# Later waits for the attention branch stores, and reordered start-up work in the state-scan and output-projection stages

A Trainium2 kernel in raw Bass, reviewed for correctness before it was run.

## The reference

~~~python
import math
import jax, jax.numpy as jnp
from jax import lax
import numpy as np
D_MODEL = 1024
BATCH = 1
SEQ = 2048
DEPTH = 1
DEC_BATCH = 1
DEC_SEQ = 64
PAST_LEN = 2048
CHUNK = 64
WINDOW = 128
WIN_CHUNKS = WINDOW // CHUNK
SWA_ROWS = min(WINDOW, PAST_LEN)
HEAD_DIM = 64
N_HEADS_A = D_MODEL // HEAD_DIM
N_KV_A = N_HEADS_A // 4
Q_PER_KV = N_HEADS_A // N_KV_A
D_ATTN = N_HEADS_A * HEAD_DIM
D_KV = N_KV_A * HEAD_DIM
D_SSD = D_MODEL
SSD_HEAD_DIM = 64
N_HEADS_B = D_SSD // SSD_HEAD_DIM
N_GROUPS = 2
HEADS_PER_GROUP = N_HEADS_B // N_GROUPS
D_STATE = 128
CONV_W = 4
D_CONV = D_SSD + 2 * N_GROUPS * D_STATE
SSD_CHUNK = 64
N_BUCKETS = 32
MAX_DISTANCE = 128
EPS = 1e-6
NEG_INF = -1e30
SPLITS = (D_ATTN, D_KV, D_KV, D_ATTN, D_CONV, D_SSD, N_HEADS_B, D_MODEL, D_MODEL)
D_IN = 2 * D_ATTN + 2 * D_KV + D_CONV + D_SSD + N_HEADS_B + 2 * D_MODEL
kernel_name = 'hybrid_swa_sink_ssd_streaming_step'
def split_points(sizes):
    pts, acc = [], 0
    for s in sizes[:-1]:
        acc += s
        pts.append(acc)
    return pts
def rmsnorm(x, w):
    xf = x.astype(jnp.float32)
    y = xf * lax.rsqrt(jnp.mean(xf * xf, axis=-1, keepdims=True) + EPS)
    return (y * w.astype(jnp.float32)).astype(x.dtype)
def t5_bucket(rel):
    nb = N_BUCKETS // 2
    max_exact = nb // 2
    ret = jnp.where(rel > 0, nb, 0)
    n = jnp.abs(rel)
    nf = jnp.maximum(n, 1).astype(jnp.float32)
    large = max_exact + (jnp.log(nf / max_exact) / math.log(MAX_DISTANCE / max_exact) * (nb - max_exact)).astype(jnp.int32)
    large = jnp.minimum(large, nb - 1)
    return ret + jnp.where(n < max_exact, n, large)
def rel_bias(table, rel):
    b = table.astype(jnp.float32)[t5_bucket(rel)]
    return jnp.moveaxis(b, -1, 0).reshape(N_KV_A, Q_PER_KV, rel.shape[0], rel.shape[1])
def sink_attention(q, k, v, bias, mask, sinks):
    s = jnp.einsum('bnlgrd,bnmgd->bngrlm', q, k).astype(jnp.float32) * (HEAD_DIM ** -0.5)
    s = jnp.where(mask[None, :, None, None], s + bias, NEG_INF)
    sink = sinks.astype(jnp.float32).reshape(1, 1, N_KV_A, Q_PER_KV, 1, 1)
    mx = jnp.maximum(jnp.max(s, axis=-1, keepdims=True), sink)
    p = jnp.exp(s - mx)
    p = p / (jnp.sum(p, axis=-1, keepdims=True) + jnp.exp(sink - mx))
    return jnp.einsum('bngrlm,bnmgd->bnlgrd', p.astype(v.dtype), v)
def swa_prompt(q, k, v, rel_table, sinks):
    bsz, T = q.shape[:2]
    n = T // CHUNK
    qb = q.reshape(bsz, n, CHUNK, N_KV_A, Q_PER_KV, HEAD_DIM)
    def band(t):
        tb = t.reshape(bsz, n, CHUNK, N_KV_A, HEAD_DIM)
        tp = jnp.pad(tb, ((0, 0), (WIN_CHUNKS - 1, 0), (0, 0), (0, 0), (0, 0)))
        return jnp.concatenate([tp[:, i:i + n] for i in range(WIN_CHUNKS)], axis=2)
    kb, vb = band(k), band(v)
    kpos = jnp.arange(WIN_CHUNKS * CHUNK)
    qpos = (WIN_CHUNKS - 1) * CHUNK + jnp.arange(CHUNK)
    bias = rel_bias(rel_table, kpos[None, :] - qpos[:, None])
    blk = jnp.arange(n)[:, None] + (kpos // CHUNK)[None, :] - (WIN_CHUNKS - 1)
    mask = (blk >= 0)[:, None, :]
    o = sink_attention(qb, kb, vb, bias, mask, sinks)
    return o.reshape(bsz, T, D_ATTN)
def swa_sample(q, k, v, cache_k, cache_v, rel_table, sinks):
    bsz, S = q.shape[:2]
    rc = cache_k.shape[1]
    kk = jnp.concatenate([cache_k.astype(k.dtype), k], axis=1)[:, None]
    vv = jnp.concatenate([cache_v.astype(v.dtype), v], axis=1)[:, None]
    qb = q.reshape(bsz, 1, S, N_KV_A, Q_PER_KV, HEAD_DIM)
    qpos = jnp.arange(S)
    kpos = jnp.arange(rc + S) - rc
    qc = jnp.floor_divide(qpos, CHUNK)[:, None]
    kc = jnp.floor_divide(kpos, CHUNK)[None, :]
    mask = ((kc <= qc) & (kc > qc - WIN_CHUNKS))[None]
    bias = rel_bias(rel_table, kpos[None, :] - qpos[:, None])
    o = sink_attention(qb, kk, vv, bias, mask, sinks)
    return o.reshape(bsz, S, D_ATTN)
def causal_conv(xpad, w, b):
    T = xpad.shape[1] - (CONV_W - 1)
    out = b + xpad[:, 0:T] * w[0]
    for i in range(1, CONV_W):
        out = out + xpad[:, i:i + T] * w[i]
    return jax.nn.silu(out)
def ssd_scan(x, dt, a, bm, cm, h0):
    bsz, T = x.shape[:2]
    L = min(SSD_CHUNK, T)
    nc = T // L
    x = x.astype(jnp.float32).reshape(bsz, nc, L, N_GROUPS, HEADS_PER_GROUP, SSD_HEAD_DIM)
    dt = dt.reshape(bsz, nc, L, N_GROUPS, HEADS_PER_GROUP)
    bm = bm.astype(jnp.float32).reshape(bsz, nc, L, N_GROUPS, D_STATE)
    cm = cm.astype(jnp.float32).reshape(bsz, nc, L, N_GROUPS, D_STATE)
    acs = jnp.cumsum(dt * a, axis=2)
    causal = jnp.tril(jnp.ones((L, L), bool))[:, :, None, None]
    seg = acs[:, :, :, None] - acs[:, :, None, :]
    decay = jnp.exp(jnp.where(causal, seg, NEG_INF))
    xdt = x * dt[..., None]
    w = jnp.einsum('bcign,bcjgn->bcijg', cm, bm)[..., None] * decay
    y = jnp.einsum('bcijgh,bcjghp->bcighp', w, xdt)
    decay_end = jnp.exp(acs[:, :, -1:] - acs)
    states = jnp.einsum('bcjgn,bcjghp->bcghpn', bm, xdt * decay_end[..., None])
    chunk_decay = jnp.exp(acs[:, :, -1])
    def step(h, inp):
        s, d = inp
        return h * d[..., None, None] + s, h
    h_last, h_in = lax.scan(step, h0, (jnp.moveaxis(states, 1, 0), jnp.moveaxis(chunk_decay, 1, 0)))
    h_in = jnp.moveaxis(h_in, 0, 1)
    y = y + jnp.einsum('bcign,bcghpn->bcighp', cm, h_in) * jnp.exp(acs)[..., None]
    return y.reshape(bsz, T, N_GROUPS, HEADS_PER_GROUP, SSD_HEAD_DIM), h_last
def mixer_layer(x, rel_table, lw, past):
    (norm_w, w_in, q_norm_w, k_norm_w, sinks, conv_w, conv_b, dt_bias, a_log,
     d_skip, ssd_norm_w, w_o_attn, w_o_ssd, w_out) = lw
    bsz, T, _ = x.shape
    h = rmsnorm(x, norm_w)
    q, k, v, z_a, xbc, z_b, dt_raw, g_a, g_b = jnp.split(h @ w_in, split_points(SPLITS), axis=-1)
    q = rmsnorm(q.reshape(bsz, T, N_HEADS_A, HEAD_DIM), q_norm_w)
    k = rmsnorm(k.reshape(bsz, T, N_KV_A, HEAD_DIM), k_norm_w)
    v = v.reshape(bsz, T, N_KV_A, HEAD_DIM)
    if past is None:
        attn = swa_prompt(q, k, v, rel_table, sinks)
        k_all, v_all = k, v
        xpad = jnp.pad(xbc, ((0, 0), (CONV_W - 1, 0), (0, 0)))
        h0 = jnp.zeros((bsz, N_GROUPS, HEADS_PER_GROUP, SSD_HEAD_DIM, D_STATE), jnp.float32)
        rows = SWA_ROWS
    else:
        cache_k, cache_v, conv_state, ssm_state = past
        attn = swa_sample(q, k, v, cache_k, cache_v, rel_table, sinks)
        k_all = jnp.concatenate([cache_k.astype(k.dtype), k], axis=1)
        v_all = jnp.concatenate([cache_v.astype(v.dtype), v], axis=1)
        xpad = jnp.concatenate([conv_state.astype(xbc.dtype), xbc], axis=1)
        h0 = ssm_state.astype(jnp.float32).reshape(bsz, N_GROUPS, HEADS_PER_GROUP, SSD_HEAD_DIM, D_STATE)
        rows = cache_k.shape[1]
    new_k = k_all[:, -rows:]
    new_v = v_all[:, -rows:]
    new_conv = xpad[:, -(CONV_W - 1):]
    xbc = causal_conv(xpad, conv_w, conv_b)
    xs, bm, cm = jnp.split(xbc, [D_SSD, D_SSD + N_GROUPS * D_STATE], axis=-1)
    xs = xs.reshape(bsz, T, N_GROUPS, HEADS_PER_GROUP, SSD_HEAD_DIM)
    bm = bm.reshape(bsz, T, N_GROUPS, D_STATE)
    cm = cm.reshape(bsz, T, N_GROUPS, D_STATE)
    dt = jax.nn.softplus(dt_raw.astype(jnp.float32) + dt_bias.astype(jnp.float32)).reshape(bsz, T, N_GROUPS, HEADS_PER_GROUP)
    a = -jnp.exp(a_log.astype(jnp.float32)).reshape(N_GROUPS, HEADS_PER_GROUP)
    y, h_last = ssd_scan(xs, dt, a, bm, cm, h0)
    y = y + d_skip.astype(jnp.float32).reshape(N_GROUPS, HEADS_PER_GROUP, 1) * xs.astype(jnp.float32)
    y = y.reshape(bsz, T, D_SSD).astype(x.dtype) * jax.nn.silu(z_b)
    y = rmsnorm(y.reshape(bsz, T, N_GROUPS, D_SSD // N_GROUPS),
                ssd_norm_w.reshape(N_GROUPS, D_SSD // N_GROUPS)).reshape(bsz, T, D_SSD)
    o_a = (attn * jax.nn.silu(z_a)) @ w_o_attn
    o_b = y @ w_o_ssd
    merged = jax.nn.sigmoid(g_a) * o_a + jax.nn.sigmoid(g_b) * o_b
    x = x + (merged @ w_out).astype(x.dtype)
    return x, new_k, new_v, new_conv, h_last.reshape(bsz, N_HEADS_B, SSD_HEAD_DIM, D_STATE)
def setup_inputs(seed: int = 0) -> dict:
    key = jax.random.key(seed)
    ks = jax.random.split(key, 24)
    def nrm(k, shape, s=1.0):
        return s * jax.random.normal(k, shape, jnp.float32)
    dt0 = jnp.exp(jax.random.uniform(ks[14], (DEPTH, N_HEADS_B), jnp.float32, math.log(1e-3), math.log(1e-1)))
    return {
        'x_prompt': nrm(ks[0], (BATCH, SEQ, D_MODEL)),
        'x_sample': nrm(ks[1], (DEC_BATCH, DEC_SEQ, D_MODEL)),
        'cache_k': nrm(ks[2], (DEPTH, DEC_BATCH, SWA_ROWS, N_KV_A, HEAD_DIM)),
        'cache_v': nrm(ks[3], (DEPTH, DEC_BATCH, SWA_ROWS, N_KV_A, HEAD_DIM)),
        'state_conv': nrm(ks[4], (DEPTH, DEC_BATCH, CONV_W - 1, D_CONV)),
        'state_ssm': nrm(ks[5], (DEPTH, DEC_BATCH, N_HEADS_B, SSD_HEAD_DIM, D_STATE), 0.3),
        'rel_table': nrm(ks[6], (N_BUCKETS, N_HEADS_A), 0.5),
        'norm_w': 1.0 + nrm(ks[7], (DEPTH, D_MODEL), 0.1),
        'w_in': nrm(ks[8], (DEPTH, D_MODEL, D_IN), D_MODEL ** -0.5),
        'q_norm_w': 1.0 + nrm(ks[9], (DEPTH, HEAD_DIM), 0.1),
        'k_norm_w': 1.0 + nrm(ks[10], (DEPTH, HEAD_DIM), 0.1),
        'sinks': nrm(ks[11], (DEPTH, N_HEADS_A), 0.5),
        'conv_w': nrm(ks[12], (DEPTH, CONV_W, D_CONV), CONV_W ** -0.5),
        'conv_b': nrm(ks[13], (DEPTH, D_CONV), 0.02),
        'dt_bias': dt0 + jnp.log(-jnp.expm1(-dt0)),
        'a_log': jnp.log(jax.random.uniform(ks[15], (DEPTH, N_HEADS_B), jnp.float32, 1.0, 16.0)),
        'd_skip': 1.0 + nrm(ks[16], (DEPTH, N_HEADS_B), 0.1),
        'ssd_norm_w': 1.0 + nrm(ks[17], (DEPTH, D_SSD), 0.1),
        'w_o_attn': nrm(ks[18], (DEPTH, D_ATTN, D_MODEL), D_ATTN ** -0.5),
        'w_o_ssd': nrm(ks[19], (DEPTH, D_SSD, D_MODEL), D_SSD ** -0.5),
        'w_out': nrm(ks[20], (DEPTH, D_MODEL, D_MODEL), D_MODEL ** -0.5),
    }
def reference(x_prompt, x_sample, cache_k, cache_v, state_conv, state_ssm, rel_table, norm_w, w_in,
              q_norm_w, k_norm_w, sinks, conv_w, conv_b, dt_bias, a_log, d_skip, ssd_norm_w,
              w_o_attn, w_o_ssd, w_out):
    xp, xs = x_prompt, x_sample
    pk, pv, pc, ps = [], [], [], []
    sk, sv, sc, ss = [], [], [], []
    for l in range(DEPTH):
        lw = (norm_w[l], w_in[l], q_norm_w[l], k_norm_w[l], sinks[l], conv_w[l], conv_b[l], dt_bias[l],
              a_log[l], d_skip[l], ssd_norm_w[l], w_o_attn[l], w_o_ssd[l], w_out[l])
        xp, k1, v1, c1, s1 = mixer_layer(xp, rel_table, lw, None)
        pk.append(k1); pv.append(v1); pc.append(c1); ps.append(s1)
        xs, k2, v2, c2, s2 = mixer_layer(xs, rel_table, lw, (cache_k[l], cache_v[l], state_conv[l], state_ssm[l]))
        sk.append(k2); sv.append(v2); sc.append(c2); ss.append(s2)
    return (xp, xs, jnp.stack(pk), jnp.stack(pv), jnp.stack(pc), jnp.stack(ps),
            jnp.stack(sk), jnp.stack(sv), jnp.stack(sc), jnp.stack(ss))
_drawn_inputs = setup_inputs
def setup_inputs(seed=0):
    import zlib
    import numpy as np
    out = dict(_drawn_inputs(seed))
    spreads = {}
    factors = {'rel_table': 2.927, 'q_norm_w': 8.0, 'sinks': 64.0}
    for name, (base, spread) in spreads.items():
        noise = np.random.default_rng([zlib.crc32(name.encode()), seed]).standard_normal(out[name].shape)
        drawn = base * np.exp(spread * noise) if base else spread * noise
        out[name] = __import__('jax').numpy.asarray(drawn.astype(out[name].dtype))
    for name, factor in factors.items():
        out[name] = (out[name] * factor).astype(out[name].dtype)
    return out
~~~

## The kernel before

This version passed the check below.

Parts that the change does not touch are left out, as marked.

~~~python
from contextlib import ExitStack
import numpy as np
import concourse.bass as bass
from concourse import mybir
FP32 = mybir.dt.float32
F32R = mybir.dt.float32r
ALU = mybir.AluOpType
ACT = mybir.ActivationFunctionType
AX = mybir.AxisListType
P = 128
D = 1024
KT = D // P
SEQ = 2048
SAMPLE = 64
TOK = SEQ + SAMPLE
CHUNK = 64
HEAD = 64
NKV = 4
NH = 16
PAIRS = NH // 2
NSTATE = 128
NCONV = 1536
TAPS = 4
UNITS = 5
BLOCK = 424
BANK = 512
TILES = SEQ // P
EPS = 1e-6
NEG = -1e30
T_Q, T_K, T_V, T_ZA, T_XBC, T_ZB, T_DT, T_GA, T_GB = 0, 8, 10, 12, 20, 32, 40, 41, 49
NT = 57
NCT = NCONV // P
COL_DT = T_DT * P
COL_G = COL_DT + NH
# ... lines 35 to 46 left out
ARENA = 12256
PARTS = {
    "hraw": (0, 4 * 4 * 352), "xbuf": (5632, 3 * D), "q_keep": (8704, 352), "w_dt": (9056, KT * 32), "ident": (9312, P),
    "a_w0": (0, KT * 256), "a_w1": (2048, KT * 256), "a_w2": (9440, KT * 256), "a_k_raw": (4728, 2 * P), "a_v_raw": (4984, 2 * (P + CHUNK)),
    "a_q_sums": (5368, P), "a_kw": (5496, HEAD), "a_qw": (5560, HEAD), "a_sink": (5624, PAIRS),
    "a_bias": (5632, PAIRS * P), "a_q_diag": (6656, PAIRS * 2 * P),
# ... lines 53 to 55 left out
    "o_b11": (0, 4 * 512), "o_b12": (2048, 4 * 512), "o_b22": (4160, 4 * 512), "o_b21": (6208, 4 * 512),
    "o_rows": (8256, D), "part": (9440, 2 * 4 * 352), "s_feat0": (9440, 20 * P), "s_norm": (12000, KT), "s_d": (12008, KT),
    "o_rows1": (9440, D), "o_raw0": (10464, 4 * P), "o_raw1": (10976, 4 * P), "o_raw3": (11488, 4 * P),
}
# ... lines 60 to 63 left out
def project_inputs(nc, io):
    io.stack = ExitStack()
    io.arena = io.stack.enter_context(nc.sbuf_tensor("arena", [P, ARENA], FP32))
    io.sems = {n: nc.alloc_semaphore(name=n) for n in (
# ... lines 68 to 70 left out
    with ctx:
        def sb(name, shape, dt=FP32):
            return ctx.enter_context(nc.sbuf_tensor(name, shape, dt))
        def pb(name, shape):
            return ctx.enter_context(nc.psum_tensor(name, shape, FP32))
        def sem(name):
            io.first_semaphores.append(nc.alloc_semaphore(name=name))
            return io.first_semaphores[-1]
        PASSES, NB, XR = 3, 352, 88
        PW = 2 * NB
        XT = PW // XR
        NX = PASSES * XT
        PAIR_COUNT = 28
        PRODUCTS = 7
        ALL = PASSES * PAIR_COUNT
        NREL = io.bucket_onehot.shape[1]
        NTT = TILES + 1
        NTH = NTT * NH
        SPLIT = SEQ - (PASSES - 1) * PW
# ... lines 90 to 94 left out
        wl = sb("wl", [P, PRODUCTS, 4, P], F32R)
        w_raw = sb("w_raw", [P, 2, KT, 2 * P])
        ws = sb("ws", [P, 3, 4, P])
        row = sb("row", [P, 2, 2, PW])
# ... lines 99 to 101 left out
        xbuf = arena(io, "xbuf", "a n", a=3)
        norm_w = sb("norm_w", [P, KT])
        q_keep = arena(io, "q_keep")
        w_dt = arena(io, "w_dt", "k n", k=KT)
        dt_a = sb("dt_a", [P, NTT, NH])
        stat = sb("stat", [P, 4, 4])
# ... lines 108 to 128 left out
        BLK = 4 * NB
        t3, t2 = (xflat[:, i * BLK:(i + 1) * BLK].rearrange("p (k n) -> p k n", k=4) for i in range(2))
        h11, h12, h21, h22 = (hraw[:, i] for i in range(4))
        RIGHT = [h11, h21, t2, h11, h12, t3, h22]
# ... lines 133 to 187 left out
        Q_PAIRS, CONV_FIRST, CONV_PAIRS = 4, 6, 6
        PREP = [6, 8, 10, 12, 14, 16, 18, 20]
        DT_PAIR = 22
        TAIL_PAIR = 20
        TAIL_ROWS = 2 * H0 * NCT
        tail_rows = q_keep[0:TAIL_ROWS, 0:P]
        LAST = PAIR_COUNT - 1
        ORDER = [0, 1, 5, 2, 6, 3, 4]
        PLACE = [ORDER.index(j) for j in range(PRODUCTS)]
        COLUMN_PAIRS = [0, 1, 2, 3, 4, 5, 10, 6, 11, 7, 12, 8, 13, 9, 14, 16, 15, 17, 18, 19, *range(20, PAIR_COUNT)]
        FUNC = {"silu": ACT.Silu, "sigmoid": ACT.Sigmoid}
# ... lines 199 to 285 left out
        def _(sp):
# ... lines 287 to 298 left out
            def store(n):
# ... lines 300 to 304 left out
                T = tile_of(i)
# ... lines 306 to 316 left out
            def load_attention():
                E = io.sems
# ... lines 319 to 351 left out
            def load_attention_weights(q):
                sp.dma_start(arena(io, f"a_w{q}", "k n", k=KT),
                             io.w_o_attn.rearrange("(k p) n -> p k n", p=P)[:, :, q * 2 * P:(q + 1) * 2 * P])\
                    .then_inc(io.sems[f"a_w_loaded{q}"], 16)
# ... lines 356 to 630 left out
        def _(dve):
# ... lines 632 to 803 left out
            for n in range(ALL):
                p, i = divmod(n, PAIR_COUNT)
                turn = p + 1 < PASSES and i == LAST
                if n:
                    finish_pair(n - 1)
# ... lines 809 to 828 left out
                if kind_at(n - 1) == "query":
                    square_row(n - 1)
                if turn:
                    h_low(p + 1, 0)
                    last_right_sum(p + 1)
# ... lines 834 to 842 left out
                if kind_at(n - 1) == "conv":
                    taps(n - 1, 0)
                if turn:
                    for j in (1, 5):
                        h_low(p + 1, j)
# ... lines 848 to 864 left out
                low(n + 1, 3)
                if turn:
                    h_low(p + 1, 2)
            finish_pair(ALL - 1)
# ... lines 869 to 997 left out
def load_split_weights(w_dram, raw, w_hi, w_lo, loaded, hi_ready, lo_ready):
    QUARTER, SLOTS = D // 4, len(raw)
# ... lines 1000 to 1014 left out
def attend(nc, io):
    ctx = ExitStack()
    with ctx:
        def sb(name, shape, dt=FP32):
            return ctx.enter_context(nc.sbuf_tensor("a_" + name, shape, dt))
        def pb(name, shape):
            return ctx.enter_context(nc.psum_tensor("a_" + name, shape, FP32))
        def sem(name):
            return io.semaphores.enter_context(nc.semaphore("a_" + name))
        w_hi = sb("w_hi", [P, KT, D], F32R)
        w_lo = sb("w_lo", [P, KT, D], F32R)
        w_raw = [arena(io, f"a_w{q}", "k n", k=KT) for q in range(3)]
        q_diag = [arena(io, "a_q_diag", "t c n", t=PAIRS, c=2), sb("q_diag", [P, PAIRS, 2, P])[:, :, :, :]]
        q_sums = [arena(io, "a_q_sums"), sb("q_sums", [P, P])[:, :]]
# ... lines 1029 to 1064 left out
        o_ps = pb("o_ps", [P, 2, BANK])
        names = ("const setup_done sink_set w_hi_ready w_lo_ready "
                 "kr_ready k_copied k_squared k_summed k_mean k_rstd k_scaled_r k_norm_r k_twice_r kd_ready "
                 "k_win_ready k_carried vt_ready v_ready ssq_ready q_mean q_rstd scores scored nmax "
                 "exped rden_r probn pt_ready ptcopied pv_ready at_ready athi_ready atlo_ready proj_done "
                 "gt_ready gate_ready branch_ready cache_k_in stored_cache first_masked")
        S = {n: sem(n) for n in names.split()}
# ... lines 1072 to 1076 left out
        for n in ("s_tables_in", "s_acs_in", "s_first_state", "s_feat_in0", "s_norm_in"):
            io.sems[n] = io.semaphores.enter_context(nc.semaphore(n))
        z_in = [sem("z_in0"), sem("z_in1")]
        g_in = [sem("g_in0"), sem("g_in1")]
        branch_out = [sem("branch_out0"), sem("branch_out1")]
        load_w, high_w, low_w = load_split_weights(io.w_o_attn, w_raw, w_hi, w_lo, w_loaded,
                                                   S["w_hi_ready"], S["w_lo_ready"])
        NREL = io.bucket_onehot.shape[1]
        block = ctx.enter_context(nc.Block())
# ... lines 1086 to 1102 left out
        def _(sp):
# ... lines 1104 to 1138 left out
            def store(m, slot):
                t = TokenTile(m)
                sp.wait_ge(S["branch_ready"], 2 * m + 2)
                sp.dma_start(io.branch[bass.ds(t.col, t.n), :], branch[0:t.n, slot, :])\
                    .then_inc(branch_out[slot], 16)
            load_z(0, 0)
            load_kv(1, 1)
# ... lines 1146 to 1179 left out
            sp.dma_start(v_win[0:CHUNK, 0, 0, :], io.cache_v[P - CHUNK:P].rearrange("t h d -> t (h d)"))\
                .then_inc(S["cache_k_in"], 16)
            refill(TILES - 1, 1)
            sp.wait_ge(S["w_lo_ready"], 4)
            sp.dma_start(arena(io, "s_tables"), io.dt_tables[:, 0:4 * (TILES + 1) * NH])\
                .then_inc(io.sems["s_tables_in"], 16)
            sp.dma_start(arena(io, "s_acs_b", "h n", h=NH), io.acs_dram[:, 0:P].partition_broadcast(P))\
                .then_inc(io.sems["s_acs_in"], 16)
            sp.dma_start(arena(io, "s_xde", "k n", k=KT), io.state_ssm.rearrange("(k p) n -> p k n", p=P))\
                .then_inc(io.sems["s_first_state"], 16)
            sp.dma_start(arena(io, "s_feat0", "t n", t=20), io.proj[T_XBC:T_DT, :, 0:P].rearrange("t p n -> p t n"))\
                .then_inc(io.sems["s_feat_in0"], 16)
            with nc.allow_non_contiguous_dma(reason="one value a partition"):
                sp.dma_start(arena(io, "s_norm"), io.ssd_norm_w.rearrange("(k p) -> p k", p=P))\
                    .then_inc(io.sems["s_norm_in"], 16)
                for h in range(2):
                    sp.dma_start(arena(io, "s_d")[h * HEAD:(h + 1) * HEAD, :],
                                 io.d_skip.rearrange("(k h) -> h k", h=2)[h, :].partition_broadcast(HEAD))\
                        .then_inc(io.sems["s_norm_in"], 16)
            sp.wait_ge(S["v_ready"], TILES)
            sp.dma_start(io.new_v_prompt.rearrange("t h d -> t (h d)"), v_win[:, 1, 1, :])\
                .then_inc(S["stored_cache"], 16)
            sp.wait_ge(S["cache_k_in"], 32)
            sp.wait_ge(S["k_norm_r"], TILES + 1)
            sp.wait_ge(S["v_ready"], TILES + 1)
            sp.dma_start(io.new_k_sample, k_norm[:, :, :]).then_inc(S["stored_cache"], 16)
            sp.dma_start(io.new_v_sample.rearrange("t h d -> t (h d)"), v_win[:, 0, 0, :])\
                .then_inc(S["stored_cache"], 16)
            store(TILES - 1, 1)
            store(TILES, 0)
            sp.wait_ge(S["stored_cache"], 64)
            sp.wait_ge(branch_out[0], 16 * (TILES // 2 + 1))
            sp.wait_ge(branch_out[1], 16 * (TILES // 2))
        @block.gpsimd
        def _(pool):
            pool.memset(half[:, :], -0.5).then_inc(S["setup_done"], 1)
            pool.wait_ge(S["setup_done"], 1)
            def key_norms(m, slot):
                pool.wait_ge(S["k_mean"], m + 1)
                pool.tensor_tensor(k_stat[:, 2, :], k_stat[:, 1, :], half[:, 0:NKV], ALU.pow).then_inc(S["k_rstd"], 1)
            def query_norms(m, slot):
                pool.wait_ge(S["q_mean"], m + 1)
                pool.tensor_tensor(q_stat[:, slot, 1, :], q_stat[:, slot, 0, :], half[:, :], ALU.pow).then_inc(S["q_rstd"], 1)
            def normalise(m, g):
                t = TokenTile(m)
                pool.wait_ge(S["rden_r"], NKV * m + g + 1)
                after(pool, S["pt_ready"], NKV * m + g - 1)
                n = t.chunks
                r = rden[:, g, :].rearrange("p (a c) -> p a c", c=2)[:, :, 0:n]
                for a in range(2):
                    last = pool.tensor_tensor(prob_n[:, g % 2, a, 0:n, :], prob[:, g, a, 0:n, 0:P],
                                              spread(r[:, a, :], P), ALU.mult)
                last.then_inc(S["probn"], 1)
            def low(m, slot, g):
                t = TokenTile(m)
                pool.wait_ge(S["athi_ready"], NKV * m + g + 1)
                pool.tensor_tensor(at_lo[:, slot, 2 * g:2 * g + 2, 0:t.n], at[:, 2 * g:2 * g + 2, 0:t.n],
                                   at_hi[:, slot, 2 * g:2 * g + 2, 0:t.n].bitcast(FP32), ALU.subtract)\
                    .then_inc(S["atlo_ready"], 1)
            key_norms(0, 0)
            query_norms(0, 0)
            def step(m, slot):
                normalise(m, 0)
                if has_prev(m):
# ... lines 1244 to 1355 left out
        def _(dve):
# ... lines 1357 to 1436 left out
            def branches(m, slot):
                t = TokenTile(m)
                after(dve, branch_out[slot], arrived(m, slot) - 16)
                dve.wait_ge(S["proj_done"], m + 1)
                for h in range(2):
# ... lines 1442 to 1489 left out
        def _(pe):
# ... lines 1491 to 1515 left out
            def scores(m, slot, g):
# ... lines 1517 to 1527 left out
                mm.then_inc(S["scores"], 1)
            def turn(m, g):
                t = TokenTile(m)
                pe.wait_ge(S["probn"], NKV * m + g + 1)
# ... lines 1532 to 1562 left out
            def project(m, slot, ks):
                t = TokenTile(m)
                for k in ks:
# ... lines 1566 to 1569 left out
                    for h in range(2):
                        n = slice(h * BANK, (h + 1) * BANK)
                        mm = split_matmul(pe, o_ps[0:t.n, h, :], at_hi[:, slot, k, 0:t.n], at_lo[:, slot, k, 0:t.n],
                                          w_hi[:, k, n], w_lo[:, k, n], k == 0, k == KT - 1)
                if ks[-1] == KT - 1:
                    mm.then_inc(S["proj_done"], 1)
            keys_values(0, 0)
# ... lines 1577 to 1581 left out
            def step(m, slot):
# ... lines 1583 to 1586 left out
                if has_next(m):
                    keys_values(m + 1, 1 - slot)
                turn(m, 0)
                part(0, 1)
                values(m, slot, 0)
                turn(m, 1)
                scores(m, slot, 3)
                part(2)
# ... lines 1595 to 1598 left out
                if has_next(m):
                    keys_turned(m + 1, 1 - slot)
                turn(m, 2)
                part(4)
                values(m, slot, 2)
# ... lines 1604 to 1608 left out
                if has_prev(m):
                    gates(m - 1, 1 - slot, 1)
                turn(m, 3)
                if has_next(m):
                    scores(m + 1, 1 - slot, 1)
# ... lines 1614 to 1616 left out
                if not has_prev(m):
                    pe.wait_ge(S["w_lo_ready"], 4)
            steps(pe, step)
            gates(TILES, 0, 0)
            project(TILES, 0, range(KT))
            gates(TILES, 0, 1)
def scan_states(nc, io):
    ctx = ExitStack()
    with ctx:
        def sb(name, shape, dt=FP32):
            return ctx.enter_context(nc.sbuf_tensor("s_" + name, shape, dt))
        def pb(name, shape):
            return ctx.enter_context(nc.psum_tensor("s_" + name, shape, FP32))
        def sem(name):
            return io.semaphores.enter_context(nc.semaphore("s_" + name))
        G = 2
        GH = NH // G
        GF = GH * HEAD
        GT = GF // P
        NTT = TILES + 1
        NX = T_DT - T_XBC
        X0, B0, C0, Z0 = 0, KT, KT + G, NCT
        w_hi = sb("w_hi", [P, KT, D], F32R)
        w_lo = sb("w_lo", [P, KT, D], F32R)
        feat = [arena(io, "s_feat0", "t n", t=NX), sb("feat", [P, NX, P])[:, :, :]]
        gate_t = sb("gate_t", [P, 2, KT, P])
        branch = sb("branch", [P, D])
        acs_b = arena(io, "s_acs_b", "h n", h=NH)
# ... lines 1645 to 1649 left out
        state = sb("state", [P, 2, D])
        into = sb("into", [P, 2, KT, P])
        tmp = sb("tmp", [P, BANK])
        y_sum = sb("y_sum", [P, G, P])
        work = sb("work", [P, 3, D])
        yx, yg, y_sq = (work[:, i, :] for i in range(3))
        final = work[:, 0:2, :].rearrange("p a (h n) -> p (a h) n", h=2)
        y_hi = sb("y_hi", [P, 2, KT, P], F32R)
        y_lo = sb("y_lo", [P, 2, KT, P], F32R)
        rows = sb("rows", [P, 3, D])
        gate, merged = rows[:, 0, :], rows[:, 1:3, :]
        raw = [arena(io, "s_w_raw"), branch[:, :]] + [rows[:, i, :] for i in range(3)]
        raw.append(gate_t[:, 1, :, :].rearrange("p k n -> p (k n)"))
        RAWS = len(raw)
# ... lines 1664 to 1677 left out
        o_ps = pb("o_ps", [P, G, BANK])
        names = ("const filled w_hi_ready w_lo_ready "
                 "state_turned state_in0 "
                 "branch_in gb_ready gb_copied gm_ready x_ready segs exps_ready mix_ready xdt_ready xde_ready "
# ... lines 1682 to 1684 left out
        S = {n: sem(n) for n in names.split()}
        for n in ("tables_in", "acs_in", "first_state", "norm_in"):
            S[n] = io.sems["s_" + n]
        for n in ("o_w_loaded0", "o_w_loaded1", "o_w_loaded2", "o_rows_in0"):
            io.sems[n] = io.semaphores.enter_context(nc.semaphore(n))
# ... lines 1690 to 1709 left out
        def _(sp):
# ... lines 1711 to 1716 left out
            def load_g(m, slot):
                t = TokenTile(m)
                after(sp, S["gt_ready"], 2 * m - 2)
                sp.dma_start(gate_t[:, slot, :, 0:t.n],
                             io.proj[T_GB:T_GB + KT, :, bass.ds(t.col, t.n)].rearrange("t p n -> p t n"))\
                    .then_inc(g_in[slot], 16)
            def load_acs(m):
                t = TokenTile(m)
                after(sp, S["segs"], m)
                after(sp, S["into_ready"], m)
                sp.dma_start(acs_b[:, :, 0:t.n],
                             io.acs_dram[:, bass.ds(t.col, t.n)].partition_broadcast(P)).then_inc(S["acs_in"], 16)
            def load_branch(m):
                t = TokenTile(m)
                after(sp, S["merged_ready"], 2 * m)
                sp.dma_start(branch[0:t.n, :], io.branch[bass.ds(t.col, t.n), :]).then_inc(S["branch_in"], 16)
            def store(m, slot):
                t = TokenTile(m)
                sp.wait_ge(S["merged_ready"], 2 * m + 2)
                sp.dma_start(io.merged[bass.ds(t.col, t.n), :], merged[0:t.n, slot, :])\
                    .then_inc(merged_out[slot], 16)
            def load_w(q):
                if q >= RAWS:
                    sp.wait_ge(S["w_lo_ready"], q - RAWS + 1)
                sp.dma_start(raw[q % RAWS],
                             io.w_o_ssd[q * P:(q + 1) * P, :]).then_inc(w_loaded[q % RAWS], 16)
            for q in range(4):
                load_w(q)
            load_feat(1, 1)
            load_acs(1)
            for q in range(4, KT):
                load_w(q)
            load_g(0, 0)
            sp.wait_ge(S["w_lo_ready"], KT)
            load_branch(0)
            load_acs(2)
            load_g(1, 1)
            def refill(m, slot):
                if not (isinstance(m, int) and m == TILES):
                    load_feat(m + 1, 1 - slot)
                if has_prev(m, 2):
                    store(m - 2, slot)
                    load_branch(m - 1)
                if not (isinstance(m, int) and m + 2 > TILES):
                    load_acs(m + 2)
                if not (isinstance(m, int) and m == TILES):
                    load_g(m + 1, 1 - slot)
            refill(1, 1)
            refill(2, 0)
            with sp.Fori(0, (TILES - 6) // 2) as j:
                for s in range(2):
                    refill(2 * j + 3 + s, 1 - s)
            for m in range(TILES - 3, TILES):
                refill(m, m % 2)
            w_out = io.w_out.rearrange("(a k p) n -> a p k n", a=2, p=P)
            sp.wait_ge(S["segs"], TILES + 1)
            sp.wait_ge(S["into_ready"], TILES + 1)
            sp.dma_start(arena(io, "o_b11", "k n", k=4), w_out[0, :, :, 0:BANK]).then_inc(io.sems["o_w_loaded0"], 16)
            sp.wait_ge(S["w_lo_ready"], KT)
            sp.wait_ge(merged_out[0], 16)
            sp.dma_start(arena(io, "o_rows"), io.merged[0:P, :]).then_inc(io.sems["o_rows_in0"], 16)
            refill(TILES, 0)
            sp.wait_ge(S["intra_ready"], 2 * TILES)
            sp.dma_start(arena(io, "o_b21", "k n", k=4), w_out[1, :, :, 0:BANK]).then_inc(io.sems["o_w_loaded1"], 16)
            sp.wait_ge(S["intra_ready"], 2 * TILES + 2)
            sp.dma_start(arena(io, "o_b22", "k n", k=4), w_out[1, :, :, BANK:D]).then_inc(io.sems["o_w_loaded2"], 16)
            store(TILES - 1, 1)
            load_branch(TILES)
            store(TILES, 0)
            for i in range(4):
# ... lines 1787 to 1871 left out
        def _(act):
            def decays(m, slot):
                t = TokenTile(m)
                r = slice(0, t.n)
# ... lines 1876 to 1904 left out
            def gates(m, h):
                t = TokenTile(m)
                act.wait_ge(S["gt_ready"], 2 * m + h + 1)
                if isinstance(m, int) and m == 0 and h == 0:
                    act.wait_ge(S["w_lo_ready"], KT)
                after(act, S["gated_o"], 2 * m - 2 + h + 1)
                act.activation(gate[0:t.n, h * BANK:(h + 1) * BANK], t_ps[0:t.n, :], ACT.Copy)\
# ... lines 1912 to 1914 left out
                act.wait_ge(S["run_done"], 4 * m + 2 * h + 1)
                if h == 0:
                    act.wait_ge(S["rstd_ready"], m + 1)
                    after(act, merged_out[slot], arrived(m, slot) - 16)
                act.activation(merged[0:t.n, slot, h * BANK:(h + 1) * BANK], o_ps[0:t.n, 0, :], ACT.Copy,
                               scale=stat[0:t.n, 1, 0, 0:1]).then_inc(S["first_part"], 1)
            def high(m, slot, g):
                t = TokenTile(m)
                v = yg[:, g * GF:(g + 1) * GF].rearrange("p (k n) -> p k n", k=GT)[:, :, 0:t.n]
                act.wait_ge(S["yg_ready"], 2 * m + g + 1)
                after(act, S["run_done"], 4 * m - 4)
                act.activation(y_hi[:, slot, g * GT:(g + 1) * GT, 0:t.n], v, ACT.Copy).then_inc(S["yhi_ready"], 1)
                after(act, S["ysum_ready"], m)
                act.activation(y_sq[:, g * GF:(g + 1) * GF].rearrange("p (k n) -> p k n", k=GT)[:, :, 0:t.n], v,
                               ACT.Square).then_inc(S["ysq_ready"], 1)
            def high_w(q):
                act.wait_ge(w_loaded[q % RAWS], 16 * (q // RAWS + 1))
                act.activation(w_hi[:, q, :], raw[q % RAWS], ACT.Copy, scale=norm_w[:, q:q + 1])\
                    .then_inc(S["w_hi_ready"], 1)
            for i in range(2):
                act.wait_ge(S["state_turned"], i + 1)
                act.activation(state[:, 1, i * BANK:(i + 1) * BANK], (st_ps, i_ps)[i][:, :], ACT.Copy)\
                    .then_inc(S["state_in0"], 1)
            act.wait_ge(S["tables_in"], 16)
            decays(0, 0)
            rows_of_gb(0, 0)
            decays_into(0, 0)
            act.wait_ge(S["norm_in"], 48)
            def first_step():
                for q in range(4):
                    high_w(q)
                high(0, 0, 0)
                decays(1, 1)
                rows_of_gb(1, 1)
                high(0, 0, 1)
                high_w(4)
                high_w(5)
                decays_into(1, 1)
                high_w(6)
                high_w(7)
            def step(m, slot):
                if isinstance(m, int) and m == 0:
                    first_step()
                    return
                if has_next(m):
                    decays(m + 1, 1 - slot)
                    decays_into(m + 1, 1 - slot)
                gates(m - 1, 0)
                high(m, slot, 0)
                first_part(m - 1, 1 - slot, 0)
                if has_next(m):
                    rows_of_gb(m + 1, 1 - slot)
                high(m, slot, 1)
                first_part(m - 1, 1 - slot, 1)
                gates(m - 1, 1)
            steps(act, step)
            gates(TILES, 0)
            first_part(TILES, 0, 0)
            gates(TILES, 1)
            first_part(TILES, 0, 1)
        @block.vector
        def _(dve):
            def low_w(q):
                dve.wait_ge(S["w_hi_ready"], q + 1)
                dve.scalar_tensor_tensor(w_lo[:, q, :], raw[q % RAWS], norm_w[:, q:q + 1], w_hi[:, q, :].bitcast(FP32),
                                         ALU.mult, ALU.subtract).then_inc(S["w_lo_ready"], 1)
            dve.memset(state[:, 0, :], 0.0).then_inc(S["filled"], 1)
            dve.memset(ones[:, :], 1.0).then_inc(S["filled"], 1)
# ... lines 1983 to 1991 left out
            def mixed(m, slot, g):
# ... lines 1993 to 1997 left out
                dve.tensor_tensor(v, v, gm[r, g, 0:t.n].unsqueeze(1).to_broadcast([t.n, GH, t.n]), ALU.mult)\
                    .then_inc(S["mix_ready"], 1)
            def times_dt(m, slot, g):
                t = TokenTile(m)
                r = slice(0, t.n)
# ... lines 2003 to 2044 left out
            def merge(m, slot, h):
                t = TokenTile(m)
                v = merged[0:t.n, slot, h * BANK:(h + 1) * BANK]
                dve.wait_ge(S["run_done"], 4 * m + 2 * h + 2)
                dve.wait_ge(S["first_part"], 2 * m + h + 1)
                dve.scalar_tensor_tensor(v, o_ps[0:t.n, 1, :], stat[0:t.n, 1, 0, 1:2], v, ALU.mult, ALU.add)\
                    .then_inc(S["both"], 1)
                dve.wait_ge(S["both"], 2 * m + h + 1)
                dve.wait_ge(S["gate_ready"], 2 * m + h + 1)
                dve.tensor_tensor(v, v, gate[0:t.n, h * BANK:(h + 1) * BANK], ALU.mult).then_inc(S["gated_o"], 1)
            def means(m):
                t = TokenTile(m)
                dve.wait_ge(S["ss_ready"], m + 1)
                after(dve, S["rstd_ready"], m)
                dve.tensor_scalar(stat[0:t.n, 0, 0, :], st_ps[0:t.n, 0:G], 1.0 / GF, EPS, ALU.mult, ALU.add)\
                    .then_inc(S["mean_ready"], 1)
            times_dt(0, 0, 0)
            times_dt(0, 0, 1)
            dve.wait_ge(S["const"], 2)
            masked(0, 0)
            mixed(0, 0, 0)
            mixed(0, 0, 1)
            dve.wait_ge(S["norm_in"], 48)
            def first_step():
                inter(0, 0, 0)
                update(0, 0)
                skipped(0, 0, 0)
                low_w(0)
                inter(0, 0, 1)
                update(0, 1)
                skipped(0, 0, 1)
                for q in range(1, 4):
                    low_w(q)
                times_dt(1, 1, 0)
                masked(1, 1)
                mixed(1, 1, 0)
                times_dt(1, 1, 1)
                mixed(1, 1, 1)
                square_sums(0)
                for q in range(4, KT):
                    low_w(q)
            def step(m, slot):
                if isinstance(m, int) and m == 0:
                    first_step()
                    return
                inter(m, slot, 0)
                update(m, 0)
                skipped(m, slot, 0)
                if has_prev(m, 2):
                    merge(m - 2, slot, 1)
                means(m - 1)
                inter(m, slot, 1)
                update(m, 1)
                skipped(m, slot, 1)
                if has_next(m):
                    times_dt(m + 1, 1 - slot, 0)
                    masked(m + 1, 1 - slot)
                    mixed(m + 1, 1 - slot, 0)
                merge(m - 1, 1 - slot, 0)
                if has_next(m):
                    times_dt(m + 1, 1 - slot, 1)
                    mixed(m + 1, 1 - slot, 1)
                square_sums(m)
            steps(dve, step)
            merge(TILES - 1, 1, 1)
# ... lines 2110 to 2119 left out
        def _(pe):
# ... lines 2121 to 2186 left out
            def run(m, slot, h, g):
                t = TokenTile(m)
                pe.wait_ge(S["ylo_ready"], 2 * m + g + 1)
                if isinstance(m, int) and m == 0 and h == 0:
                    pe.wait_ge(S["w_lo_ready"], 4 * g + 4)
                if g == 0:
                    after(pe, S["first_part"], 2 * m + h)
# ... lines 2194 to 2240 left out
def project_out(nc, io):
    ctx = ExitStack()
    with ctx:
        def sb(name, shape, dt=FP32):
            return ctx.enter_context(nc.sbuf_tensor("o_" + name, shape, dt))
        def pb(name, shape):
            return ctx.enter_context(nc.psum_tensor("o_" + name, shape, FP32))
        def sem(name):
            return io.semaphores.enter_context(nc.semaphore("o_" + name))
        PLAIN = 4
        PAIRS_FROM, PAIRS_TO = PLAIN // 2, TILES // 2
        H = KT // 2
# ... lines 2253 to 2255 left out
        BANK_OF = [0, 1, 2, 0, 3, 4, 5]
# ... lines 2257 to 2269 left out
        o_ps = pb("o_ps", [P, 6, BANK])
        names = ("w_hi_ready w_lo_ready t_ready turned hi_ready lo_ready copied sums_ready pair_hi_ready "
                 "pair_lo_ready product_ready added")
        S = {n: sem(n) for n in names.split()}
# ... lines 2274 to 2279 left out
        RAW_ORDER = [W11, W21, W22, W12]
        SUM_ORDER = [WT1, WT3, WT2, WT4]
        RAW_OF = {W11: b11, W21: b21, W22: b22, W12: b12}
        SUM_OF = {WT1: b11, WT3: b12, WT2: b22, WT4: b21}
        LEFT_OF = {A11: raw[0], A12: raw[1], S4: s4, S2: s2, S1: s1, S3: s3, A22: raw[3]}
# ... lines 2285 to 2290 left out
        OUTPUTS = [[(0, 0)], [(0, 0)], [(0, 1)], [(0, 1), (1, 0), (1, 1)], [(0, 1), (1, 1)], [(1, 0), (1, 1)], [(1, 0)]]
# ... lines 2292 to 2425 left out
        def _(dve):
# ... lines 2427 to 2434 left out
            def low_w(i):
# ... lines 2436 to 2438 left out
                dve.tensor_tensor(w_lo[:, j], RAW_OF[j], w_hi[:, j].bitcast(FP32), ALU.subtract)\
                    .then_inc(S["w_lo_ready"], 1)
            def weight_sum(i):
                dve.wait_ge(S["w_lo_ready"], 4)
                after(dve, S["t_ready"], i)
                first = [b12, b22, b22, b21][i]
                second = [b11, b12, b11, b22][i]
                dve.tensor_tensor(SUM_OF[SUM_ORDER[i]], first, second, ALU.subtract).then_inc(S["t_ready"], 1)
            def low_t(i):
# ... lines 2448 to 2450 left out
                dve.tensor_tensor(w_lo[:, j], SUM_OF[j], w_hi[:, j].bitcast(FP32), ALU.subtract)\
                    .then_inc(S["w_lo_ready"], 1)
            def add(slot, h, bank, rows_used=P):
                v = xo[0:rows_used, slot, h * BANK:(h + 1) * BANK]
# ... lines 2455 to 2467 left out
            def pair_sums(n):
                if n == PAIRS_FROM:
                    dve.wait_ge(S["w_lo_ready"], 7)
                    dve.wait_ge(S["t_ready"], 4)
                else:
# ... lines 2473 to 2526 left out
                    if n + 1 < PAIRS_TO:
                        pair_low(n + 1, j)
                add_pair(n, 6)
            dve.wait_ge(x_in[TILES % 4], 16 * (TILES // 4 + 1))
            for h, (half, bank) in enumerate(((0, 0), (1, 0), (0, 1), (1, 2))):
                dve.wait_ge(S["product_ready"], product_at(PAIRS_TO, max(0, h - 1)))
                if h > 1:
                    dve.wait_ge(S["added"], added_at["tile", TILES, h - 2])
                add(TILES % 4, half, bank, SAMPLE)
        @block.tensor
        def _(pe):
            def turn(t):
                k = TokenTile(t)
                pe.wait_ge(rows_in[t % 2], 16 * (t // 2 + 1))
                for h in range(2):
                    if 0 < t <= PLAIN:
                        pe.wait_ge(S["lo_ready"], 2 * (t - 1) + h + 1)
                    elif t > PLAIN:
                        pe.wait_ge(S["copied"], 2 * (t - 1 - PLAIN) + h + 1)
                    for i in range(H):
                        f = (h * H + i) * P
                        mm = pe.transpose(t_ps[:, h, i * P:i * P + k.n], rows[t % 2][0:k.n, f:f + P], ident[0:k.n, 0:k.n])
                    mm.then_inc(S["turned"], 1)
            def multiply(bank, left, right, n, first, last, more=False):
                for i in range(H):
                    mm = split_matmul(pe, o_ps[0:n, bank, :], m_hi[:, left, i, 0:n], m_lo[:, left, i, 0:n],
                                      w_hi[:, right, i, :], w_lo[:, right, i, :], first and i == 0, last and i == H - 1,
                                      more)
                return mm
            turn(0)
            for t in range(PLAIN):
                turn(t + 1)
                pe.wait_ge(S["lo_ready"], 2 * t + 2)
                for h in range(2):
                    if t == 0:
                        pe.wait_ge(S["w_lo_ready"], 2 * h + 2)
                    else:
                        after(pe, S["added"], added_at.get(("tile", t - 2, h), 0))
                    a, b = left_slots(t)
                    bank = 2 * (t % 2) + h
                    multiply(bank, a, (W11, W12)[h], P, True, False)
                    multiply(bank, b, (W21, W22)[h], P, False, True).then_inc(S["product_ready"], 1)
                    if t == PLAIN - 1 and h == 0:
                        turn(PLAIN + 1)
            for n in range(PAIRS_FROM, PAIRS_TO):
                for j in range(7):
                    pe.wait_ge(S["pair_lo_ready"], pair_at(n, j))
                    if n == PAIRS_FROM:
                        pe.wait_ge(S["w_lo_ready"], [4, 4, 4, 7, 5, 6, 8][j])
                    if j == 3:
                        pe.wait_ge(S["added"], added_at["pair", n, 0])
                    elif n > PAIRS_FROM:
                        pe.wait_ge(S["added"], added_at["pair", n - 1, 3 if j == 0 else j])
                    elif BANK_OF[j] < 4:
                        pe.wait_ge(S["added"], added_at["tile", 2 + BANK_OF[j] // 2, BANK_OF[j] % 2])
                    multiply(BANK_OF[j], j, j, P, j != 3, True, j == 3).then_inc(S["product_ready"], 1)
                    if j == 2 and n + 1 < PAIRS_TO:
                        turn(2 * n + 2)
                    if j == 2 and n + 1 == PAIRS_TO:
                        turn(TILES)
                    if j == 3 and n + 1 < PAIRS_TO:
                        turn(2 * n + 3)
            pe.wait_ge(S["lo_ready"], 2 * PLAIN + 2)
            for j, (bank, parts) in enumerate(((0, [(0, W11)]), (1, [(1, W21)]), (2, [(0, WT1), (1, W22)]))):
                pe.wait_ge(S["added"], added_at["pair", PAIRS_TO - 1, 3 if j == 0 else j])
                for i, (left, right) in enumerate(parts):
                    mm = multiply(bank, left, right, SAMPLE, i == 0, i == len(parts) - 1)
                mm.then_inc(S["product_ready"], 1)
_INS = ["x_prompt", "x_sample", "cache_k", "cache_v", "state_conv", "state_ssm", "rel_table", "norm_w", "w_in",
        "q_norm_w", "k_norm_w", "sinks", "conv_w", "conv_b", "dt_bias", "a_log", "d_skip", "ssd_norm_w",
        "w_o_attn", "w_o_ssd", "w_out"]
_OUTS = [(1, SEQ, D), (1, SAMPLE, D), (1, 1, P, NKV, HEAD), (1, 1, P, NKV, HEAD), (1, 1, TAPS - 1, NCONV),
         (1, 1, NH, HEAD, NSTATE), (1, 1, P, NKV, HEAD), (1, 1, P, NKV, HEAD), (1, 1, TAPS - 1, NCONV),
# ... lines 2600 to 2610 left out
def build(nc, ins, outs):
# ... lines 2612 to 2631 left out
    def scratch(name, shape):
        return nc.dram_tensor(name, shape, FP32, kind="Internal").ap()
# ... lines 2634 to 2648 left out
def kernel(**inputs):
# ... lines 2650 to 2653 left out
    for name in _INS + ["bucket_onehot"]:
        a = bucket_onehot() if name == "bucket_onehot" else np.ascontiguousarray(inputs[name])
        arrays[f"in_{name}_dram"] = a
        ins[name] = nc.dram_tensor(f"in_{name}_dram", a.shape, mybir.dt.from_np(a.dtype), kind="ExternalInput").ap()
    outs = [nc.dram_tensor(f"out_{i}_dram", shape, FP32, kind="ExternalOutput").ap()
# ... lines 2659 to 2663 left out
~~~

## The change

The change removes idle time at the two stage boundaries. The attention stage no longer waits on its last branch stores. Their semaphores go to the scan stage, where SP waits just before loading the branch and ScalarE just before its first `high`. The scan start-up brings forward loads, decays and `times_dt` work that need not wait for all eight weight blocks. The output projection starts its first product on one weight block and transposes the second token tile while the next block is prepared.

~~~diff
--- before.py
+++ after.py
@@ -1207,10 +1207,9 @@
                 .then_inc(S["stored_cache"], 16)
             store(TILES - 1, 1)
             store(TILES, 0)
             sp.wait_ge(S["stored_cache"], 64)
-            sp.wait_ge(branch_out[0], 16 * (TILES // 2 + 1))
-            sp.wait_ge(branch_out[1], 16 * (TILES // 2))
+            io.branch_out = branch_out
         @block.gpsimd
         def _(pool):
             pool.memset(half[:, :], -0.5).then_inc(S["setup_done"], 1)
             pool.wait_ge(S["setup_done"], 1)
@@ -1746,12 +1745,14 @@
             load_acs(1)
             for q in range(4, KT):
                 load_w(q)
             load_g(0, 0)
-            sp.wait_ge(S["w_lo_ready"], KT)
-            load_branch(0)
             load_acs(2)
             load_g(1, 1)
+            sp.wait_ge(S["w_lo_ready"], KT)
+            sp.wait_ge(io.branch_out[0], 16 * (TILES // 2 + 1))
+            sp.wait_ge(io.branch_out[1], 16 * (TILES // 2))
+            load_branch(0)
             def refill(m, slot):
                 if not (isinstance(m, int) and m == TILES):
                     load_feat(m + 1, 1 - slot)
                 if has_prev(m, 2):
@@ -1942,10 +1943,12 @@
             act.wait_ge(S["norm_in"], 48)
             def first_step():
                 for q in range(4):
                     high_w(q)
+                decays(1, 1)
+                act.wait_ge(io.branch_out[0], 16 * (TILES // 2 + 1))
+                act.wait_ge(io.branch_out[1], 16 * (TILES // 2))
                 high(0, 0, 0)
-                decays(1, 1)
                 rows_of_gb(1, 1)
                 high(0, 0, 1)
                 high_w(4)
                 high_w(5)
@@ -2072,11 +2075,11 @@
                 low_w(0)
                 inter(0, 0, 1)
                 update(0, 1)
                 skipped(0, 0, 1)
+                times_dt(1, 1, 0)
                 for q in range(1, 4):
                     low_w(q)
-                times_dt(1, 1, 0)
                 masked(1, 1)
                 mixed(1, 1, 0)
                 times_dt(1, 1, 1)
                 mixed(1, 1, 1)
@@ -2554,18 +2557,22 @@
                                       more)
                 return mm
             turn(0)
             for t in range(PLAIN):
-                turn(t + 1)
+                if t:
+                    turn(t + 1)
                 pe.wait_ge(S["lo_ready"], 2 * t + 2)
                 for h in range(2):
-                    if t == 0:
-                        pe.wait_ge(S["w_lo_ready"], 2 * h + 2)
-                    else:
+                    if t:
                         after(pe, S["added"], added_at.get(("tile", t - 2, h), 0))
                     a, b = left_slots(t)
                     bank = 2 * (t % 2) + h
+                    if t == 0:
+                        pe.wait_ge(S["w_lo_ready"], (1, 4)[h])
                     multiply(bank, a, (W11, W12)[h], P, True, False)
+                    if t == 0 and h == 0:
+                        turn(1)
+                        pe.wait_ge(S["w_lo_ready"], 2)
                     multiply(bank, b, (W21, W22)[h], P, False, True).then_inc(S["product_ready"], 1)
                     if t == PLAIN - 1 and h == 0:
                         turn(PLAIN + 1)
             for n in range(PAIRS_FROM, PAIRS_TO):
~~~

## The check

The check is the build for the chip, then a run in the instruction-level simulator with its race detector on. The run must end, and the outputs must be finite and agree with the reference within bounds. The ways it can end:

A. it passes
B. a data race: two accesses to the same memory (SBUF, PSUM or DRAM) that nothing orders, a PSUM bank conflict among them
C. a semaphore race: a wait that different increments can meet, or an increment or clear that is not ordered with a wait and can change what the wait sees
D. deadlock or hang: instructions wait on each other for ever, whether the build finds the cycle, the simulator stops, or the run times out
E. NaN or inf turns up in an output or on the way
F. wrong values: finite, but they differ from the reference by more than the check allows
G. a read of memory that was never written or still holds another tile's data, or an access out of bounds
H. the build refuses the kernel: no space, an operand or instruction that the hardware rules do not allow, or a check of the builder such as low-precision accumulation
I. the chip stops the program with an error

## The review, before the run

**Scan stage, SP order (highest risk).** `load_acs(2)` and `load_g(1, 1)` used to follow `sp.wait_ge(S["w_lo_ready"], KT)`. They now precede it.

`load_g(1, 1)` writes `gate_t[:, 1]`. That memory is also a weight staging buffer: `raw.append(gate_t[:, 1, :, :].rearrange("p k n -> p (k n)"))`. The list is `s_w_raw`, `branch`, three `rows`, then `gate_t[:, 1]`, so `RAWS` is 6 and `raw[5]` is `gate_t[:, 1]`. Weight block 5 lands there. ScalarE reads it in `high_w(5)` and VectorE in `low_w(5)`.

Among the waits SP has passed by the time it issues `load_g(1, 1)` are:
- `load_w(6)` and `load_w(7)` wait for `w_lo_ready` >= 1 and >= 2. Neither reaches 6, the count that `low_w(5)` produces.
- `load_acs(2)` waits for `segs` and `into_ready` at 2. From the visible code, `into_ready` appears to come from ScalarE's `decays_into(1, 1)`, which follows `high_w(5)`. That would cover the ScalarE read.
- `load_g` itself has `after(sp, S["gt_ready"], 2 * m - 2)`, which is 0 for m = 1 and orders nothing.

No visible wait covers `low_w(5)`. It runs late on VectorE, after `masked(1, 1)`, both `mixed`, `times_dt(1, 1, 1)` and `square_sums(0)`, then `low_w(4)`. ScalarE can finish `decays_into(1, 1)` while VectorE is still in that list. SP may then overwrite `raw[5]` with gate data before or during the subtraction that makes `w_lo[:, 5, :]`. The removed ordering was exactly `w_lo_ready` >= 8. A late `low_w(5)` would also give wrong values, but the unordered pair comes first under the detector.

**`load_acs(2)` alone.** It writes `acs_b`, which is not in `raw`, and keeps its waits on both counters. Safe.

**`load_branch(0)`.** `branch` is `raw[1]`, used for blocks 1 and 7. The load still follows `w_lo_ready` >= 8, and now both `branch_out` waits, so the DRAM read of `io.branch` is ordered. Safe.

**Counts on `branch_out`.** Slot 0 stores tiles 0, 2, …, 16: nine stores, 144 = 16 * (8 + 1). Slot 1 has eight, 128. Both waits ask for the full totals. The semaphores come from `io.semaphores`, so they outlive the attention context.

**Reuse of the attention `branch` SBUF.** The last stores may still be reading it when the scan begins. ScalarE waits before its first write of `y_hi` and `y_sq`. Whether an earlier writer (VectorE through `skipped`, or SP loads into `rows`) overlaps depends on allocations not shown. This is a second, weaker race suspicion.

**ScalarE order.** `decays(1, 1)` now runs before `high(0, 0, 0)`. It needs `load_acs(1)`, issued before the later weight loads. The steady step also puts decays first. No cycle seen.

**VectorE order.** `times_dt(1, 1, 0)` now precedes `low_w(1..3)`. It would deadlock if PE put tile 1's x transposes behind `run(0)`, which needs `w_lo_ready` >= 4. The steady order, with `merge(m - 1, …)` after the next tile's `mixed`, suggests runs lag by a tile. Probably safe.

**Output projection.** `RAW_ORDER` is W11, W21, W22, W12. W11 needs count 1, W21 needs 2, and W12 after W22 needs 4; the new waits are 1, 2 and 4. `turn(1)` writes `t_ps`, separate from the open group in `o_ps` bank 0, and `lo_ready` >= 2 already frees `t_ps`. The accumulation flags are unchanged. `added_at` for t = 0 was never waited on before either.

**Numerics, shapes and build.** No operand, dtype, tile size or allocation changes.

The least trusted place is `load_g(1, 1)` ahead of the `w_lo_ready` wait.

Chances: A 9%, B 82%, C 1%, D 4%, E 0.5%, F 2%, G 1%, H 0.4%, I 0.1%.

Forecast: B.

## The result

The version failed with a data race.

~~~text
RaceCondition: Single-core race (core 0)
WRITE(s_gate_t) without proper synchronization with prior op READ(s_gate_t) which is DVE instruction #2308, but this WRITE is only synchronized with DVE instructions through #2298. The current op is SDMA packets on HWDGE queue of SP (qSPDynamicHW) engines 0,1,2,3,4,5,6,7,8,9,10,11,12,13,14,15 (#480 on engine 0).
Prior Instruction I-21295 : DVE TensorScalarPtr wait:S[s_w_hi_ready]>=6 out=[dt.float32r@s_w_lo_set+5120:[[8192, 128], [1, 1024]]] in=[dt.float32@s_gate_t_set+1024:[[2048, 128], [1, 1024]], dt.float32@arena_set+12005:[[12256, 128], [1, 1]], dt.float32@s_w_hi_set+5120:[[8192, 128], [1, 1024]]] op0=AluOpType.mult reverse0=False op1=AluOpType.subtract reverse1=False apply_transpose=False is_tensor_scalar_addr=False is_scalar_tensor_tensor=True is_tensor_tensor_scan=False negate_second_output=False  update:S[s_w_lo_ready]++1
Current Instruction I-20053 :  SP DMACopy out=[dt.float32@s_gate_t_set+1024:[[2048, 128], [128, 8], [1, 128]]] in=[dt.float32@proj_set+13246592:[[2112, 128], [270336, 8], [1, 128]]] queue=qSPDynamicHW mode=Copy oob_is_err=True cce_op=AluOpType.bypass single_packet=False ant_dge_precooked=True  update:S[s_g_in1]+=16
~~~

## The repair

A later version passed the same check. Against the failing version:

~~~diff
--- before.py
+++ after.py
@@ -1741,23 +1741,23 @@
                              io.w_o_ssd[q * P:(q + 1) * P, :]).then_inc(w_loaded[q % RAWS], 16)
             for q in range(4):
                 load_w(q)
             load_feat(1, 1)
             load_acs(1)
             for q in range(4, KT):
                 load_w(q)
             load_g(0, 0)
             load_acs(2)
-            load_g(1, 1)
             sp.wait_ge(S["w_lo_ready"], KT)
             sp.wait_ge(io.branch_out[0], 16 * (TILES // 2 + 1))
             sp.wait_ge(io.branch_out[1], 16 * (TILES // 2))
             load_branch(0)
+            load_g(1, 1)
             def refill(m, slot):
                 if not (isinstance(m, int) and m == TILES):
                     load_feat(m + 1, 1 - slot)
                 if has_prev(m, 2):
                     store(m - 2, slot)
                     load_branch(m - 1)
                 if not (isinstance(m, int) and m + 2 > TILES):
                     load_acs(m + 2)
                 if not (isinstance(m, int) and m == TILES):
~~~

## Which parts matter

Each of these was run through the same check:

- only the part of the repair at lines 1750 to 1750 (from `load_g(1, 1)`) of the failing version: deadlocked ("DeadlockException: Deadlock detected! / simulate(): machine quiescent with 5 timeline(s) still parked — deadlock: /   core 0 I-20067: parked on SemWait { wait: SyncWait { sync_type: semaphore, id: 195, ant_name: Some("s_merged_ready"), wait_mode: sem_ge_imm, wait_value: Some(2), wait_reg: None }, receive_overhead_ns: 0 }")
- only the part of the repair at lines 1755 to 1755 (from `def refill(m, slot):`) of the failing version: failed with a data race, as before

## Why

The failing version moves `load_g(1, 1)` ahead of `sp.wait_ge(S["w_lo_ready"], KT)` on SP. That wait was the only visible ordering between the gate load and the last weight read of the same memory.

The memory has two uses. `load_g(1, 1)` fills `gate_t[:, 1]`. The line `raw.append(gate_t[:, 1, :, :].rearrange("p k n -> p (k n)"))` makes that slot the last weight staging buffer. The list holds `s_w_raw`, `branch`, three `rows` and this slot, so `RAWS` is 6 and `raw[5]` is `gate_t[:, 1]`. Weight block 5 is staged there, read by `high_w(5)` on ScalarE and again by `low_w(5)` on VectorE.

The tool's operands confirm both sides.
- The prior read takes `s_gate_t_set+1024`, which is slot 1 because a slot holds 8 * 128 = 1024 values. It writes `s_w_lo_set+5120`, and 5120 = 5 * 1024. It waits for `s_w_hi_ready` >= 6, which is `q + 1` with q = 5. This is `low_w(5)`.
- The write goes to the same offset and increments `s_g_in1`. Its source offset is 13246592 = 49 * 128 * 2112 + 128. That is feature tile `T_GB` = 49 at token column 128, so the instruction is `load_g(1, 1)`.

These are the visible waits that bear on it among those SP had passed before issuing it (`load_acs(1)` waits for lower counts than `load_acs(2)`, and the waits of `load_feat(1, 1)` are in omitted lines).
- `load_w(6)` and `load_w(7)` wait for `w_lo_ready` at 1 and 2, which covers `low_w(0)` and `low_w(1)`. `low_w(5)` brings the count to 6.
- `load_acs(2)` waits for `segs` and `into_ready` at 2.
- The wait inside `load_g` asks for `2 * m - 2` = 0.

On VectorE, `low_w(5)` comes after `masked(1, 1)`, both `mixed`, `times_dt(1, 1, 1)`, `square_sums(0)` and `low_w(4)`. The tool says that the write is ordered only through VectorE instruction #2298, while the read is #2308. Which wait supplies #2298 is not shown.

The repair removes the early call and issues it again after `w_lo_ready` reaches `KT` = 8. At that count all eight `low_w` have finished reading, so this restores a real dependency and does not merely silence the checker.

Both edits are needed, as the runs of parts show.
- With only the later call added, the early one remains and the race is reported as before.
- With only the early call deleted, the run deadlocks. Of the five parked timelines the message shows one, waiting for `s_merged_ready` >= 2; it does not name the engine, but the visible waits on that semaphore are all SP's. By count this is `store(0, 0)` in `refill(2, 0)`, the first wait there for that value. The next load into gate slot 1 is `load_g(3, 1)`, which comes later in the same `refill`. An engine that needs tile 1's gate therefore waits for a load that SP cannot reach, and SP waits for merges behind that engine. The engine's own wait is in omitted lines, so this last link is inferred.

The place after the `branch_out` waits and after `load_branch(0)` is not what cures the race; the `w_lo_ready` wait is. By count, `w_lo_ready` >= 6 before the early call would also cover the read (not run).

The early `load_acs(2)`, the moved `branch_out` waits, the ScalarE and VectorE reordering and the output-projection changes all stay in the passing version, so without the early `load_g(1, 1)` they do not produce this failure. The evidence does not show whether the overwrite would happen in time to corrupt data in this run.

## On a chip

Harm is possible on a chip: the gate DMA could replace weight block 5 before or while VectorE subtracts, leaving a wrong `w_lo[:, 5, :]` and wrong branch outputs. This rests on the code and on the Trainium skill page "Trainium Architecture — The Big Picture", which says that engines synchronize only through semaphores and that unsynced access to the same memory is a real hazard. Whether the timing would actually hit it is not shown.

## The review in hindsight

The review was right in letter and in cause. The deciding step was to resolve `raw[5]` to `gate_t[:, 1]` by counting the list, and then to compare the visible waits that SP had passed before `load_g(1, 1)` with the count of 6 that `low_w(5)` produces. It also separated the two readers, noting that `into_ready`, if it comes from `decays_into` as it appears to, would cover the ScalarE read but that "No visible wait covers `low_w(5)`". The tool named exactly that VectorE read.

Its second suspicion, that an earlier writer in the scan stage might overlap the attention `branch` buffer while its last stores are in flight, was ranked weaker. The repaired version keeps those waits where they were and passes, so nothing came of it in this check.

## What to carry to other kernels

When a load is moved ahead of a semaphore wait, list every name for its destination, including staging lists built from views of other tensors. For each remaining reader of that memory, compare the count its last read produces with the counts that the issuing queue has already waited for. A wait that covers one reader on one engine need not cover a second reader on another. When the load is moved back, make sure that it is still issued once, since here dropping it alone deadlocked.
